# A change to a kernel

A Trainium2 kernel in Tile. Each change is traced through the code before it is run; then its result is given, and at the end why.

## The inputs

From the reference program:

~~~python
D_MODEL = 1024
BATCH = 1
SEQ = 2048
DEPTH = 1
GRID_W = 64
CTX_LEN = 256
D_INNER = 2 * D_MODEL
BRANCH_W = D_INNER // 4
RG_W = BRANCH_W
RG_HEADS = 8
RG_HD = RG_W // RG_HEADS
RG_CONV = 4
RG_C = 8.0
SC_W = BRANCH_W
SC_CONV = 3
FN_W = BRANCH_W
FN_GROUPS = 4
FN_GD = FN_W // FN_GROUPS
SSD_W = BRANCH_W
SSD_HD = 64
SSD_HEADS = SSD_W // SSD_HD
SSD_GROUPS = 2
SSD_STATE = 64
SSD_CONV = 4
SSD_CHUNK = 128
SSD_XBC = SSD_W + 2 * SSD_GROUPS * SSD_STATE
SSD_DT = 2 * SSD_HEADS
CONV4_PAD = (2, 1)
NORM_EPS = 1e-6
COL_WIDTHS = (RG_W, SSD_XBC, SSD_DT, RG_W, SSD_W, SC_W, SC_W, SC_W, SC_W, FN_W, FN_W)
SCAN_COLS = RG_W + SSD_XBC + SSD_DT
IN_COLS = sum(COL_WIDTHS)
kernel_name = "hybrid_rglru_conv_fourier_ssd_block"
_first_inputs = setup_inputs
_narrow_inputs = setup_inputs
~~~

The reference program's inputs, by name, type and shape:

~~~text
x: float32 [1, 2048, 1024]
c: float32 [1, 1024]
ctx: float32 [1, 256, 1024]
c_ctx: float32 [1024]
ada_w: float32 [1, 1024, 3072]
ada_b: float32 [1, 3072]
norm_w: float32 [1, 1024]
w_in: float32 [1, 1024, 5392]
w_out: float32 [1, 2048, 1024]
rg_conv_w: float32 [1, 4, 512]
rg_conv_b: float32 [1, 512]
rg_gate_a_w: float32 [1, 2, 8, 64, 64]
rg_gate_a_b: float32 [1, 2, 512]
rg_gate_x_w: float32 [1, 2, 8, 64, 64]
rg_gate_x_b: float32 [1, 2, 512]
rg_lambda: float32 [1, 2, 512]
sc_conv_w: float32 [1, 3, 512]
ssd_conv_w: float32 [1, 4, 768]
ssd_conv_b: float32 [1, 768]
ssd_dt_bias: float32 [1, 2, 8]
ssd_a_log: float32 [1, 2, 8]
ssd_d: float32 [1, 8]
ssd_norm_w: float32 [1, 512]
final_norm_w: float32 [1024]
~~~

## The kernel

This version passes the check below. Parts that the changes do not touch are left out, as marked.

~~~python
from contextlib import ExitStack
import numpy as np
import concourse.bass as bass
import concourse.tile as tile
from concourse import mybir
F32 = mybir.dt.float32
F32R = mybir.dt.float32r
BF16 = mybir.dt.bfloat16
AF = mybir.ActivationFunctionType
ALU = mybir.AluOpType
MUL, ADD, SUB, MIN, MAX = ALU.mult, ALU.add, ALU.subtract, ALU.min, ALU.max
T = 2048
TC = 256
D = 1024
EPS = 1e-6
NF = 258
C_NW, C_ADA, C_RGW, C_RGB = 0, 8, 24, 40
C_GA, C_GX, C_LAM, C_SCW = 44, 52, 60, 68
C_SSW, C_SSB, NCOL = 80, 104, 114
C_SNW = 110
B_RGX, B_XBC, B_RGG, B_SCB, B_SCC, B_SCX, B_SCG, B_FNG = 0, 4, 10, 14, 18, 22, 26, 30
NAMES = ["x", "ctx", "cc", "ada", "adag", "adabg", "cols", "wblk", "wz", "wfT", "wout",
         "gw", "dtb", "alog", "ssdd", "fnw",
         "ident", "maskf", "maskb", "ftab", "ctab", "alt"]
def constants():
    k = {}
    k["ident"] = np.eye(128, dtype=np.float32)
    r = np.arange(128)
    k["maskf"] = (r[None, :] >= r[:, None]).astype(np.float32)
# ... lines 30 to 38 left out
    for par in range(2):
        for w in range(4):
# ... lines 41 to 44 left out
            si[ph % 1024 == 0] = 0.0
            tabs.append(np.stack([co, si]).astype(np.float32))
    k["ctab"] = np.ascontiguousarray(np.stack(tabs).reshape(8, 2, 128, 2, NF).transpose(3, 0, 1, 2, 4))
    k["alt"] = np.where(f % 2 == 0, 1.0, -1.0).astype(np.float32)[None]
    return k
def fn_order():
    p0 = [g * 128 + k for g in range(4) for k in range(64)]
    q0 = [g * 128 + (64 if k == 0 else 128 - k) for g in range(4) for k in range(64)]
    return np.array(p0 + q0)
def layout(x, c, ctx, c_ctx, ada_w, ada_b, norm_w, w_in, w_out, rg_conv_w, rg_conv_b, rg_gate_a_w, rg_gate_a_b,
           rg_gate_x_w, rg_gate_x_b, rg_lambda, sc_conv_w, ssd_conv_w, ssd_conv_b, ssd_dt_bias, ssd_a_log, ssd_d,
           ssd_norm_w, final_norm_w):
    a = {}
    ca = np.ascontiguousarray
    a["x"] = ca(x[0])
    a["ctx"] = ca(ctx[0])
    a["cc"] = ca(np.stack([c[0].reshape(8, 128).T, c_ctx.reshape(8, 128).T], -1))
    a["ada"] = ca(ada_w[0][:, :2048].reshape(4, 2, 128, 2048).transpose(0, 2, 1, 3))
    a["adag"] = ca(ada_w[0][:, 2048:].reshape(8, 128, 1024))
    a["adabg"] = ca(ada_b[0][None, 2048:])
    def col(v):
        return v.reshape(-1, 128).T
    parts = [col(norm_w[0]), col(ada_b[0][:2048])]
    parts += [col(rg_conv_w[0][k]) for k in range(4)] + [col(rg_conv_b[0])]
# ... lines 69 to 71 left out
    parts += [col(ssd_conv_w[0][k]) for k in range(4)] + [col(ssd_conv_b[0]), col(ssd_norm_w[0])]
    a["cols"] = ca(np.concatenate(parts, 1))
    w = w_in[0]
    rgx, xbc, dtc = w[:, 0:512], w[:, 512:1280], w[:, 1280:1296]
    rgg, z = w[:, 1296:1808], w[:, 1808:2320]
    scb, scc, scx, scg = (w[:, 2320 + 512 * i:2832 + 512 * i] for i in range(4))
    fnx, fng = w[:, 4368:4880], w[:, 4880:5392]
    perm = fn_order()
    blocks = np.concatenate([rgx, xbc, rgg, scb, scc, scx, scg, fng[:, perm]], 1)
    nb = blocks.shape[1] // 128
    a["wblk"] = ca(blocks.reshape(8, 128, nb, 128).transpose(2, 1, 0, 3))
    wz = np.concatenate([z[:, :256], dtc, z[:, 256:]], 1)
    a["wz"] = ca(wz.reshape(8, 128, 528))
    a["wfT"] = ca(fnx.reshape(1024, 4, 128).transpose(1, 2, 0))
    wo = w_out[0]
    wo = np.concatenate([wo[:1024], wo[1024:1536][perm], wo[1536:]], 0)
    a["wout"] = ca(wo.reshape(16, 128, 1024))
    gw = np.zeros((128, 2, 2, 4, 128), np.float32)
    for d in range(2):
        for j, g in enumerate((rg_gate_a_w, rg_gate_x_w)):
            for hd in range(8):
                b, o = hd // 2, 64 * (hd % 2)
                gw[o:o + 64, d, j, b, o:o + 64] = g[0, d, hd]
    a["gw"] = gw
    a["dtb"] = ca(ssd_dt_bias[0].reshape(1, 16))
    a["alog"] = ca(ssd_a_log[0].reshape(1, 16))
    a["ssdd"] = ca(ssd_d[0].reshape(1, 8))
# ... lines 99 to 101 left out
def build(tc, A, out):
# ... lines 103 to 105 left out
    def pool_of(name, side=None, bufs=1):
        return tc.tile_pool(name=name, bufs=bufs, side=side, reuse_waits="tile")
    def f32(ap):
        return ap.bitcast(F32)
    def ld(dst, src):
        return nc.sync.dma_start(out=dst, in_=src)
    st = ld
    def copy_hi(dst, src):
        act.activation(dst, src, AF.Copy)
    def mm3(ps, wh, wl, xh, xl, start, stop):
        pe.matmul(ps, wh, xh, start=start, stop=False)
        pe.matmul(ps, wh, xl, start=False, stop=False)
        pe.matmul(ps, wl, xh, start=False, stop=stop)
    def softplus(pl, x, n, dst, scale_in=1.0, tag=None, bufs=None):
        t = [pl.tile([128, n], F32, name=f"sp{i}", tag=tag or f"sp{i}", bufs=bufs) for i in range(4)]
        y, e, s, p = t
        dve.tensor_scalar(y, x, scale_in, None, MUL)
        dve.scalar_tensor_tensor(e, y, -1.0, y, MUL, MAX)
        act.activation(e, e, AF.Exp, scale=-1.0)
        dve.tensor_scalar(s, e, 2.0, None, ADD)
        dve.reciprocal(s, s)
# ... lines 127 to 132 left out
        dve.tensor_scalar(y, y, 0.0, None, MAX)
        dve.scalar_tensor_tensor(dst, p, 2.0, y, MUL, ADD)
    es = ExitStack()
    cst = es.enter_context(pool_of("cst", left))
    hp = es.enter_context(pool_of("hp", left))
    ps = es.enter_context(tc.tile_pool(name="ps", bufs=1, space=bass.MemoryType.PSUM))
    dr = es.enter_context(tc.tile_pool(name="dr", bufs=1, space=bass.MemoryType.DRAM))
    def bank(tag):
        return ps.tile([128, 512], F32, name="ps_" + tag, tag=tag, bufs=2)
    nbank = [0]
    def mbank(four):
        nbank[0] += 1
        return bank("tr" if four and nbank[0] % 2 else "mm")
    def H16(name, dt=F32R, shape=(8, 512)):
        return hp.tile([128, *shape], dt, name=name, tag="H16", bufs=8)
    def one(name):
        return cst.tile([128, 1], F32, name=name, tag=name, bufs=4)
    ident = cst.tile([128, 128], F32, name="ident")
    cols = cst.tile([128, NCOL], F32, name="cols")
    cc = cst.tile([128, 8, 2], F32, name="cc")
    sil = cst.tile([128, 8, 2], F32, name="sil")
    ld(cc, A["cc"])
    ld(cols, A["cols"])
    ld(ident, A["ident"])
    th0 = cst.tile([128, 8, 2], F32, name="th0")
    act.activation(th0, cc, AF.Tanh, scale=0.5)
    dve.scalar_tensor_tensor(sil, th0, 1.0, cc, ADD, MUL)
    dve.tensor_scalar(sil, sil, 0.5, None, MUL)
    mhalf = cst.tile([128, 1], F32, name="mhalf")
    dve.memset(mhalf, -0.5)
    ssw = cst.tile([128, 30], F32, name="ssw")
    dve.tensor_scalar(ssw, cols[:, C_SSW:C_SSW + 30], 0.5, None, MUL)
    scw = cst.tile([128, 12], F32, name="scw")
    dve.tensor_scalar(scw, cols[:, C_SCW:C_SCW + 12], 0.5, None, MUL)
    gsc = cst.tile([128, 16], F32, name="gsc")
    dve.tensor_scalar(gsc, cols[:, C_GA:C_GA + 16], 0.5, None, MUL)
    wpe = ExitStack()
    wp = wpe.enter_context(pool_of("wp", left))
    def split(hi, lo, raw, eng):
        copy_hi(hi, raw)
        eng.tensor_tensor(lo, raw, f32(hi), SUB)
    wcount = [0]
    def wload(b):
        i = wcount[0] % 2
        wcount[0] += 1
        hi = wp.tile([128, 8, 128], F32R, name="whi", tag=f"whi{i}")
        lo = wp.tile([128, 8, 128], F32R, name="wlo", tag=f"wlo{i}")
        for j in range(2):
            raw = wp.tile([128, 4, 128], F32, name="wraw", tag="wraw", bufs=1)
            ld(raw, A["wblk"][b][:, 4 * j:4 * j + 4])
            split(hi[:, 4 * j:4 * j + 4], lo[:, 4 * j:4 * j + 4], raw, (pool, dve)[j])
        return hi, lo
    def proj(w, hh, hl, n=512, four=True):
        p = mbank(four)
        for k in range(8):
            mm3(p[:, :n], w[0][:, k], w[1][:, k], hh[:, k, :], hl[:, k, :], k == 0, k == 7)
        return p
    p1 = ExitStack()
    qw = p1.enter_context(pool_of("qw", right))
    q1 = p1.enter_context(pool_of("q1", right))
    qe = p1.enter_context(pool_of("qe", right))
    def xload(src):
        xt = q1.tile([128, 1024], F32, name="xt", tag="xt", bufs=4)
        ld(xt, src)
        return xt
    def norm_rows(xt):
        junk = q1.tile([128, 1024], BF16, name="junk")
        ss, rs = one("ss"), one("rs")
        act.activation(junk, xt, AF.Square, accum_out=ss)
        dve.tensor_scalar(rs, ss, 1.0 / D, EPS, MUL, ADD)
        pool.tensor_tensor(rs, rs, mhalf, ALU.pow)
        dve.tensor_scalar(xt, xt, rs, None, MUL)
        return xt
    sil4 = cst.tile([128, 8, 4], F32R, name="sil4")
    copy_hi(sil4[:, :, 0:2], sil)
    dve.tensor_tensor(sil4[:, :, 2:4], sil, f32(sil4[:, :, 0:2]), SUB)
    aps = [bank("ba"), bank("bb"), bank("ba"), bank("bb")]
    ars = [H16(f"adar{q}", F32, (2, 2048)) for q in range(4)]
    for q in range(4):
        for j in range(2):
            ld(ars[q][:, j], A["ada"][q, :, j])
    for q in range(4):
        ar = ars[q]
        ah, al = H16(f"adah{q}", F32R, (2, 2048)), H16(f"adal{q}", F32R, (2, 2048))
        for j in range(2):
            split(ah[:, j], al[:, j], ar[:, j], dve)
        for j in range(2):
            k = 2 * q + j
            for n in range(4):
                c = slice(512 * n, 512 * (n + 1))
                pe.matmul(aps[n][0:4, :], sil4[:, k], ah[:, j, c], start=(k == 0), stop=False)
                pe.matmul(aps[n][0:2, :], sil4[:, k, 0:2], al[:, j, c], start=False, stop=(k == 7))
    xcs = [norm_rows(xload(A["ctx"][128 * j:128 * (j + 1), :])) for j in range(2)]
    arow = hp.tile([4, 2048], F32, name="arow", tag="H16", bufs=8)
    for n in range(4):
        if n % 2:
            act.activation(arow[:, 512 * n:512 * (n + 1)], aps[n][0:4, :], AF.Copy)
        else:
            dve.tensor_copy(arow[:, 512 * n:512 * (n + 1)], aps[n][0:4, :])
    apt = bank("ba")
    for j in range(16):
        pe.transpose(apt[:, 4 * j:4 * j + 4], arow[:, 128 * j:128 * (j + 1)], ident[0:4, 0:4])
    mod = cst.tile([128, 2, 16], F32, name="mod")
    for who in range(2):
        av = apt[:, 0:64].rearrange("p (j w) -> p w j", w=4)
        dve.tensor_tensor(mod[:, who], av[:, who], cols[:, C_ADA:C_ADA + 16], ADD)
        dve.tensor_tensor(mod[:, who], mod[:, who], av[:, 2 + who], ADD)
        dve.scalar_tensor_tensor(mod[:, who, 8:16], mod[:, who, 8:16], 1.0, cols[:, C_NW:C_NW + 8], ADD, MUL)
    def to_h(xts, who, hi, lo):
        n = 128 * len(xts)
        for k in range(8):
            tp = bank("tr")
            for j, xt in enumerate(xts):
                pe.transpose(tp[:, 128 * j:128 * (j + 1)], xt[:, 128 * k:128 * (k + 1)], ident)
            sc, sh = mod[:, who, 8 + k:9 + k], mod[:, who, k:k + 1]
            act.activation(hi[:, k, :], tp[:, :n], AF.Identity, bias=sh, scale=sc)
            hr = q1.tile([128, 512], F32, name="hr", tag="hr", bufs=2)
            dve.tensor_scalar(hr[:, :n], tp[:, :n], sc, sh, MUL, ADD)
            (pool, dve)[k % 2].tensor_tensor(lo[:, k, :], hr[:, :n], f32(hi[:, k, :]), SUB)
    raw_d = [dr.tile([128, T + 3], F32, name=f"raw_d{i}") for i in range(4)]
    rawc_d = [dr.tile([128, TC + 3], F32, name=f"rawc_d{i}") for i in range(4)]
    zero = cst.tile([128, 3], F32, name="zero")
    dve.memset(zero, 0.0)
    u_d = [dr.tile([128, T], F32, name=f"u_d{i}") for i in range(4)]
    xsb_d = [dr.tile([4, 128, 640], F32, name=f"xsb_d{i}") for i in range(4)]
    xsbc_d = dr.tile([2, 128, 640], F32, name="xsbc_d")
    bt_d = dr.tile([128, T], F32, name="bt_d")
    ct_d = dr.tile([128, T], F32, name="ct_d")
    z_d = [dr.tile([128, 512], F32, name=f"z_d{i}") for i in range(16)]
    ycat = [dr.tile([16, 128, 512], F32, name=f"ycat{i}") for i in range(4)]
    yfn_d = [dr.tile([128, T], F32, name=f"yfn_d{i}") for i in range(4)]
    hf_d = [dr.tile([128, T], F32, name=f"hf_d{i}") for i in range(4)]
    gate_d = dr.tile([1, 1024], F32, name="gate_d")
    cst_d = [dr.tile([128, 128], F32, name=f"cst_d{d}") for d in range(2)]
    hb_d = [dr.tile([128, 256], F32, name=f"hb_d{i}") for i in range(16)]
    def conv_silu(pl, b, projs, n, emit, nb=3):
        wc = [ssw[:, 6 * k + b:6 * k + b + 1] for k in range(4)]
        bc = ssw[:, 24 + b:25 + b]
        prev = None
        nt = len(projs)
        def finish(i, raw):
            u = pl.tile([128, n], F32, name="cu", tag="cu", bufs=nb)
            th = pl.tile([128, n], F32, name="cth", tag="cth", bufs=(nb + 1) // 2)
            act.activation(u[:, :n], raw[:, 2:2 + n], AF.Identity, bias=bc, scale=wc[2])
            for k in (0, 1, 3):
                dve.scalar_tensor_tensor(u[:, :n], raw[:, k:k + n], wc[k], u[:, :n], MUL, ADD)
            act.activation(th[:, :n], u[:, :n], AF.Tanh)
            dve.scalar_tensor_tensor(u[:, :n], th[:, :n], 1.0, u[:, :n], ADD, MUL)
            emit(i, u)
        for i, pf in enumerate(projs):
            p = pf()
            raw = pl.tile([128, n + 3], F32, name="craw", tag="craw", bufs=nb)
            act.activation(raw[:, 2:2 + n], p[:, :n], AF.Copy)
            if i == 0:
                pool.memset(raw[:, 0:2], 0.0)
            else:
                dve.tensor_copy(raw[:, 0:2], prev[:, n:n + 2])
                dve.tensor_copy(prev[:, n + 2:n + 3], raw[:, 2:3])
                finish(i - 1, prev)
            if i == nt - 1:
                pool.memset(raw[:, n + 2:n + 3], 0.0)
                finish(i, raw)
            prev = raw
    def xbc_emit(pl, b, ctx):
        m = 2 if ctx else 4
        def emit(tt, u):
            if not ctx and b >= 4:
                st((bt_d, ct_d)[b - 4][:, 512 * tt:512 * tt + 512], u)
            if b == 5:
                return
            tp = bank("bb" if ctx else "tr")
            for j in range(m):
                pe.transpose(tp[:, 128 * j:128 * (j + 1)], u[:, 128 * j:128 * (j + 1)], ident)
            tv = pl.tile([128, 128 * m], F32, name="tv", tag="tv", bufs=1 if ctx else 2)
            dve.tensor_copy(tv[:, :128 * m], tp[:, :128 * m])
            dst = xsbc_d if ctx else xsb_d[tt]
            st(dst[:, :, 128 * b:128 * (b + 1)].rearrange("c t n -> t c n"),
               tv[:, :128 * m].rearrange("t (c n) -> t c n", n=128))
        return emit
    hc = H16("hc", F32R, (2, 8, 256))
    hch, hcl = hc[:, 0], hc[:, 1]
    to_h(xcs, 1, hch, hcl)
    def pad(blk):
        st(raw_d[blk][:, 0:2], zero[:, 0:2])
        st(raw_d[blk][:, T + 2:T + 3], zero[:, 0:1])
        st(rawc_d[blk][:, 0:2], zero[:, 0:2])
        st(rawc_d[blk][:, TC + 2:TC + 3], zero[:, 0:1])
    def rgx(w, blk, hh, hl, n, dst):
        p = proj(w, hh, hl, n, False)
        ev = qe.tile([128, 512], F32, name="ev", tag="ev", bufs=2)
        dve.tensor_copy(ev[:, :n], p[:, :n])
        st(dst, ev[:, :n])
    h_hi, h_lo = [], []
    def make_h(tt):
        xts = [norm_rows(xload(A["x"][512 * tt + 128 * j:512 * tt + 128 * (j + 1), :])) for j in range(4)]
        h_hi.append(H16(f"h_hi{tt}"))
        h_lo.append(H16(f"h_lo{tt}"))
        to_h(xts, 0, h_hi[tt], h_lo[tt])
    def rgx_main(tt, blk, w):
        rgx(w, blk, h_hi[tt], h_lo[tt], 512, raw_d[blk][:, 2 + 512 * tt:514 + 512 * tt])
    def rgx_ctx(blk, w):
        rgx(w, blk, hch, hcl, TC, rawc_d[blk][:, 2:TC + 2])
    wr = []
    for b in range(3):
        hi = qw.tile([128, 8, 128], F32R, name="whi", tag="whi", bufs=3)
        lo = qw.tile([128, 8, 128], F32R, name="wlo", tag="wlo", bufs=3)
        raw = q1.tile([128, 8, 128], F32, name="wraw", tag="xt", bufs=4)
        ld(raw, A["wblk"][b])
        split(hi, lo, raw, pool)
        wr.append((hi, lo))
    rgx_ctx(0, wr[0])
    rgx_ctx(1, wr[1])
    dtw = q1.tile([128, 2, 8, 16], F32R, name="dtw")
    dtf = q1.tile([128, 8, 16], F32, name="dtf")
    ld(dtf, A["wz"][:, :, 256:272].rearrange("k p n -> p k n"))
    split(dtw[:, 0], dtw[:, 1], dtf, pool)
    dtr = cst.tile([128, 18, 16], F32, name="dtr")
    p = bank("mm")
    for k in range(8):
        mm3(p[0:16, :TC], dtw[:, 0, k], dtw[:, 1, k], hch[:, k], hcl[:, k], k == 0, k == 7)
    ev = qe.tile([128, 512], F32, name="ev", tag="ev", bufs=2)
    dve.tensor_copy(ev[0:16, :TC], p[0:16, :TC])
    p = bank("tr")
    for c in range(2):
        pe.transpose(p[:, 16 * c:16 * c + 16], ev[0:16, 128 * c:128 * c + 128], ident[0:16, 0:16])
    dve.tensor_copy(dtr[:, 0:2], p[:, 0:32].rearrange("p (c q) -> p c q", c=2))
    make_h(0)
    with pool_of("qc", right) as qc:
        def xbc_ctx(b):
            w = wload(B_XBC + b)
            conv_silu(qc, b, [lambda: proj(w, hch, hcl, TC, False)], TC, xbc_emit(qc, b, True), 1)
        rgx_ctx(2, wr[2])
        rgx_ctx(3, wload(3))
        rgx_main(0, 0, wr[0])
        make_h(1)
        rgx_main(0, 1, wr[1])
        xbc_ctx(0)
        rgx_main(0, 2, wr[2])
        xbc_ctx(1)
        rgx_main(1, 0, wr[0])
        make_h(2)
        rgx_main(1, 1, wr[1])
        xbc_ctx(2)
        rgx_main(1, 2, wr[2])
        xbc_ctx(3)
        xbc_ctx(4)
        rgx_main(2, 0, wr[0])
    for blk in range(4):
        pad(blk)
    make_h(3)
    rgx_main(2, 1, wr[1])
    rgx_main(2, 2, wr[2])
    for blk in range(3):
        rgx_main(3, blk, wr[blk])
    w = wload(3)
    for tt in range(4):
        rgx_main(tt, 3, w)
    p1.close()
    spl = cst.tile([128, 8], F32, name="spl")
    softplus(cst, cols[:, C_LAM:C_LAM + 8], 8, spl, -1.0)
    lam = cst.tile([128, 2, 8], F32, name="lam")
    for i, m in enumerate((-4.0, 4.0)):
        dve.tensor_scalar(lam[:, i], spl, m, None, MUL)
    rgp = ExitStack()
    rg = rgp.enter_context(pool_of("rg", right))
    NR = 512
    def r2(name):
        return rg.tile([128, 2, NR + 4], F32, name=name, tag=name, bufs=2 if name in ("r_u", "r_e") else 1)
    def rg_pair(us, n):
        u, e2 = r2("r_u"), r2("r_e")
        al = slice(us[0][1], us[-1][1] + 1)
        for blk, d, g, src, conv, keep, init in us:
            if conv:
                ld(e2[:, d, :n + 3], src)
                wc = [cols[:, C_RGW + 4 * k + blk:C_RGW + 4 * k + blk + 1] for k in range(4)]
                dve.tensor_scalar(u[:, d, :n], e2[:, d, 2:2 + n], wc[2], cols[:, C_RGB + blk:C_RGB + blk + 1], MUL, ADD)
                for k in (0, 1, 3):
                    dve.scalar_tensor_tensor(u[:, d, :n], e2[:, d, k:k + n], wc[k], u[:, d, :n], MUL, ADD)
                if keep is not None:
                    st(keep, u[:, d, :n])
            else:
                ld(u[:, d, :n], src)
        ua = u[:, al, :n]
        uh = rg.tile([128, 2, NR], F32R, name="uh", tag="uh", bufs=1)
        ul = rg.tile([128, 2, NR], F32R, name="ul", tag="ul", bufs=1)
# ... lines 418 to 437 left out
        act.activation(ea, ea, AF.Sqrt, scale=1.0 / 16)
        for blk, d, *_ in us:
            (dve, pool)[d].tensor_tensor(v[:, d, :n], v[:, d, :n], e2[:, d, :n], MUL)
        for blk, d, g, src, conv, keep, init in us:
# ... lines 442 to 445 left out
    def rg_gates(blk, d):
        g = r2("r_u")[:, 0, 0:256].rearrange("p (j n) -> p j n", j=2)
        ld(g, A["gw"][:, d, :, blk])
        gh = rg.tile([128, 2, 128], F32R, name="gh", tag=f"gh{d}")
        gl = rg.tile([128, 2, 128], F32R, name="gl", tag=f"gl{d}")
        split(gh, gl, g, pool)
        return gh, gl
    hs = cst.tile([128, 2, 4], F32, name="hs")
    dve.memset(hs, 0.0)
    NU = T // NR
    for blk in range(4):
# ... lines 457 to 459 left out
        for i in range(NU):
            us, spans = [], []
            for d, t in enumerate((i, NU - 1 - i)):
                s = slice(NR * t, NR * t + NR)
                spans.append(s)
                if 2 * i < NU:
                    us.append((blk, d, gts[d], raw_d[blk][:, NR * t:NR * t + NR + 3], True, u_d[blk][:, s], init[d]))
                else:
                    us.append((blk, d, gts[d], u_d[blk][:, s], False, None, init[d]))
            v, spare = rg_pair(us, NR)
            if 2 * i >= NU:
                for d in range(2):
                    ld(spare[:, d, :NR], hf_d[blk][:, spans[d]])
                pool.tensor_tensor(v[:, :, :NR], v[:, :, :NR], spare[:, :, :NR], ADD)
            for d in range(2):
                st(hf_d[blk][:, spans[d]], v[:, d, :NR])
    rgp.close()
    with pool_of("qz", left) as qz:
        for half in range(2):
            wzs = []
            i = (wcount[0] + half) % 2
            wh3, wl3 = (wp.tile([128, 3, 264], F32R, name=f"wz_{n}", tag=f"w{n}{i}") for n in ("hi", "lo"))
            for k in range(8):
                if k < 3:
                    raw = wp.tile([128, 264], F32, name="wz_raw", tag="wraw", bufs=1)
                    wh, wl = wh3[:, k], wl3[:, k]
                else:
                    raw = qz.tile([128, 264], F32, name="wz_raw", tag="wz_raw", bufs=3)
                    i = (5 * half + k - 3) % 8
                    wh = qz.tile([128, 264], F32R, name="wz_hi", tag=f"wz_hi{i}")
                    wl = qz.tile([128, 264], F32R, name="wz_lo", tag=f"wz_lo{i}")
                ld(raw, A["wz"][k, :, 264 * half:264 * half + 264])
                split(wh, wl, raw, (pool, dve)[k % 2])
                wzs.append((wh, wl))
            for b in range(16):
                hh, hl = h_hi[b // 4], h_lo[b // 4]
                s = slice(128 * (b % 4), 128 * (b % 4) + 128)
                zp = mbank(True)
                for k in range(8):
                    mm3(zp[:, :264], hh[:, k, s], hl[:, k, s], *wzs[k], k == 0, k == 7)
                zt = qz.tile([128, 256], F32, name="zt", tag="zt", bufs=1)
                o = 8 * half
                act.activation(zt, zp[:, o:o + 256], AF.Copy)
                dve.tensor_copy(dtr[:, 2 + b, o:o + 8], zp[:, 256 * (1 - half):256 * (1 - half) + 8])
                st(z_d[b][:, 256 * half:256 * half + 256], zt)
    with pool_of("q2", left) as q2:
        for b in range(6):
            w = wload(B_XBC + b)
            conv_silu(q2, b, [lambda tt=tt: proj(w, h_hi[tt], h_lo[tt], 512, False) for tt in range(4)], 512, xbc_emit(q2, b, False))
    def c16(t):
        return t.rearrange("p (c q) -> p c q", q=16)
    def c28(t):
        return t.rearrange("p (c d h) -> p c d h", d=2, h=8)
    def bc(ap, n):
        return ap[:, :, None].to_broadcast([128, 8, n])
    def h64(t):
        return t.rearrange("p (h q) -> p h q", q=64)
    PK = {n: slice(288 * i, 288 * i + 288) for i, n in enumerate(("dt", "cs", "wgt", "ecs"))}
    PK["dec"] = slice(1152, 1152 + 144)
    NPK = 1296
    def dec_of(pk):
        return pk[:, PK["dec"]].rearrange("p (c d h) -> p c d h", d=2, h=4)
    def weigh(xw, xs, w):
        pool.tensor_tensor(h64(xw), h64(xs[:, 0:512]), bc(w, 64), MUL)
        return xw
    def states(xs, xw):
        p = bank("ba")
        for g in range(2):
            pe.matmul(p[64 * g:64 * g + 64, 0:256], xs[:, 512 + 64 * g:576 + 64 * g], xw[:, 256 * g:256 * g + 256],
                      start=True, stop=True)
        return p
    def advance(new, old, p, dec):
        dve.tensor_tensor(h64(new), h64(old), dec[:, :, None].to_broadcast([128, 4, 64]), MUL)
        dve.tensor_tensor(new, new, p[:, 0:256], ADD)
    pk_d = dr.tile([128, NPK], F32, name="pk_d")
    hf0_d = dr.tile([128, 256], F32, name="hf0_d")
    with pool_of("sp", right) as sp:
        maskf = sp.tile([128, 128], F32, name="maskf")
        maskb = sp.tile([128, 128], F32, name="maskb")
        ld(maskf, A["maskf"])
        ld(maskb, A["maskb"])
        rowb = sp.tile([128, 32], F32, name="rowb")
        ld(rowb[:, 0:16], A["dtb"].partition_broadcast(128))
        ld(rowb[:, 16:32], A["alog"].partition_broadcast(128))
        def t1(name):
            return sp.tile([128, 288], F32, name=name, tag="t1", bufs=8)
        pk = sp.tile([128, NPK], F32, name="pk")
# ... lines 547 to 578 left out
        def step(src, c, d, cur):
            xs = sp.tile([128, 640], F32, name="xs", tag="xs", bufs=3)
            ld(xs, src)
            xw = sp.tile([128, 512], F32, name="xw", tag="xw", bufs=3)
            p = states(xs, weigh(xw, xs, c28(wgt)[:, c, d]))
            nxt = sp.tile([128, 256], F32, name="hst", tag="hst", bufs=3)
            if cur is None:
                dve.tensor_copy(nxt, p[:, 0:256])
            else:
                advance(nxt, cur, p, dec_of(pk)[:, c, d])
            return nxt
        for n in range(2):
            s = slice(512 * n, 512 * (n + 1))
            p = bank("bb")
            for k in range(8):
                g3 = [sp.tile([128, 512], t, name=f"gst{i}", tag=f"gst{i}", bufs=2 if i == 0 else 1)
# ... lines 595 to 598 left out
            gr = sp.tile([1, 512], F32, name="gr", tag="gr")
# ... lines 600 to 609 left out
    zsp = [dr.tile([8, 128, n], F32, name=f"zsp{n}") for n in (260, 256)]
    znd = dr.tile([1, 260], F32, name="znd")
    f4 = ExitStack()
    fo = f4.enter_context(pool_of("fo", right))
    ft = fo.tile([128, 129], F32, name="ft")
    ld(ft, A["ftab"])
    for kind in range(2):
# ... lines 617 to 619 left out
        for k in range(8):
            wt = fo.tile([128, 4, 128], F32, name="wft", tag="wft", bufs=2)
# ... lines 622 to 626 left out
            wh.append(fo.tile([128, 260], F32R, name="wfh", tag=f"wfh{k}"))
            wl.append(fo.tile([128, 260], F32R, name="wfl", tag=f"wfl{k}"))
# ... lines 629 to 632 left out
        for par in range(2):
            for w in range(4):
# ... lines 635 to 638 left out
                for kh in range(2):
                    ks = slice(4 * kh, 4 * kh + 4)
                    f = fo.tile([128, 4, 128], F32, name="fold", tag="f", bufs=2)
                    fl = fo.tile([128, 4, 128], F32, name="foldl", tag="fl", bufs=1)
# ... lines 643 to 655 left out
                    fh = fo.tile([128, 4, 128], F32R, name="fh", tag="fh", bufs=2)
                    fr = fo.tile([128, 4, 128], F32R, name="fr", tag="fr", bufs=2)
# ... lines 658 to 663 left out
                zt = fo.tile([128, 260], F32, name="zt", tag="zt", bufs=2)
                act.activation(zt[:, :nk], zps[:, :nk], AF.Copy)
                st(zsp[kind][4 * par + w], zt[:, :nk])
        if kind == 0:
# ... lines 668 to 672 left out
            zt = fo.tile([128, 260], F32, name="zt", tag="zt", bufs=2)
# ... lines 674 to 677 left out
    altf = fz.tile([1, 2 * NF], F32, name="altf")
    ld(altf, A["alt"])
    alt = fz.tile([1, 2 * NF], F32R, name="alt")
    copy_hi(alt, altf)
    znf = fz.tile([1, 260], F32, name="znf")
    ld(znf, znd)
    zn = fz.tile([1, 2, 260], F32R, name="zn")
    split(zn[:, 0], zn[:, 1], znf, dve)
    def e1(name, parts=128):
        return fz.tile([128, NF], F32, name=name, tag="e1", bufs=12)
    for ft_ in range(2):
        acc = {}
        for kind in range(2):
            nk = 260 if kind == 0 else 256
            for par in range(2):
                units = [0, 1] + ([2] if kind == 0 else [])
                pp = [bank(t) for t in ("ba", "bb", ("ba", "bb")[par])[:len(units)]]
                for w in range(4):
                    i = 4 * par + w
                    zr = fz.tile([128, nk], F32, name="zr", tag="zr", bufs=2)
                    ld(zr, zsp[kind][i])
                    zz = fz.tile([128, 2, nk], F32R, name="zz", tag="zz", bufs=3)
                    split(zz[:, 0], zz[:, 1], zr, dve)
                    cr = fz.tile([128, NF], F32, name="cr", tag="cr", bufs=2)
                    ld(cr, A["ctab"][ft_, i, kind])
                    ct = fz.tile([128, 2, NF], F32R, name="ct", tag="ct", bufs=3)
# ... lines 704 to 724 left out
        lo1 = 1 if ft_ == 0 else 0
        def put(dst, t, m, fwd_at, n, lo=0):
            st(dst[:, fwd_at:fwd_at + n - lo], t[:m, lo:n])
        for un in range(2):
# ... lines 729 to 734 left out
            P, Q = yfn_d[un], yfn_d[2 + un]
# ... lines 736 to 766 left out
        for g in range(4):
            Q = yfn_d[2 + g // 2]
# ... lines 769 to 779 left out
    maskf = sd.tile([128, 128], F32, name="maskf2")
    maskb = sd.tile([128, 128], F32, name="maskb2")
    ld(maskf, A["maskf"])
    ld(maskb, A["maskb"])
    pk = sd.tile([128, 3, 256], F32, name="pk2")
# ... lines 785 to 787 left out
    wdec = sd.tile([128, 192], F32, name="wdec")
# ... lines 789 to 792 left out
    dskip = sd.tile([128, 8], F32, name="dskip")
    ld(dskip, A["ssdd"].partition_broadcast(128))
    def d2(name, shape=(512,), tag=None, bufs=1):
        return sd.tile([128, *shape], F32, name=name, tag=tag or name, bufs=bufs)
    def hin_of(c):
        t = sd.tile([128, 512], F32, name="hin", tag="hin", bufs=2)
        ld(t[:, 256:512], hb_d[c])
        return t
# ... lines 801 to 803 left out
    def ssd_head(c):
        hin = hins[c]
        xs = sd.tile([128, 640], F32, name="xs", tag="xs", bufs=2)
        ld(xs, xsb_d[c // 4][c % 4])
        bt = sd.tile([128, 128], F32, name="bt", tag="bt", bufs=1)
        ld(bt, bt_d[:, 128 * c:128 * (c + 1)])
        ct = sd.tile([128, 2, 128], F32, name="cct", tag="cct", bufs=1)
        for i in range(2):
            ld(ct[64 * i:64 * i + 64], ct_d[:, 128 * c:128 * (c + 1)].rearrange("(g p) t -> p g t", g=2))
        ch, cl = (sd.tile([128, 2, 128], F32R, name=n, tag=n) for n in ("ch", "cl"))
# ... lines 814 to 828 left out
        for g in range(2):
# ... lines 830 to 832 left out
            hs = sd.tile([128, 512], F32R, name="hs", tag="hs")
# ... lines 834 to 844 left out
        for g in range(2):
            hd = slice(4 * g, 4 * g + 4)
            cs2 = []
            for d in range(2):
                ci = sd.tile([128, 4, 128], F32, name="ci", tag="ci", bufs=3)
# ... lines 850 to 875 left out
        act.activation(tz, z, AF.Tanh, scale=0.5)
# ... lines 877 to 884 left out
        tp = bank("bb")
# ... lines 886 to 891 left out
    def ssd_chunk(c):
        if c == 0:
            ssd_head(0)
        if c < 15:
            ssd_head(c + 1)
        ssd_tail(c)
    NEARLY = 2
# ... lines 899 to 902 left out
    def gate(p, pl):
        tg = pl.tile([128, 512], F32, name="tg", tag="tg", bufs=2)
        act.activation(tg, p, AF.Tanh, scale=0.5)
        dve.scalar_tensor_tensor(tg, tg, 1.0, p, ADD, MUL)
        return tg
    def scv(name):
        return q3.tile([128, 512], F32, name=name, tag="scv", bufs=6)
# ... lines 910 to 912 left out
        for tt in range(4):
# ... lines 914 to 919 left out
        for tt in range(4):
# ... lines 921 to 930 left out
        for tt in range(4):
# ... lines 932 to 934 left out
        for tt in range(4):
# ... lines 936 to 939 left out
    def rggate(blk):
        w = wload(B_RGG + blk)
        for tt in range(4):
            y = scv("gy")
            ld(y, hf_d[blk][:, 512 * tt:512 * (tt + 1)])
            p = proj(w, h_hi[tt], h_lo[tt])
            sg = gate(p, q3)
            pool.tensor_tensor(y, y, sg, MUL)
            st(ycat[tt][blk], y)
    for cb in range(4):
        shortconv(cb)
    for blk in range(4):
        rggate(blk)
    p3.close()
    wo_hi, wo_lo = [], []
    def oproj(b, op_, q, yr, yhl):
        tt, o = b // 4, 128 * (b % 4)
        ld(yr, ycat[tt][4 * q:4 * q + 4, :, o:o + 128].rearrange("b c t -> c b t"))
        split(yhl[:, 0], yhl[:, 1], yr, dve)
        for j in range(4):
            for n in range(2):
                s = slice(512 * n, 512 * (n + 1))
                pe.matmul(op_[n], yhl[:, 0, j], wo_hi[q][:, j, s], start=(q == 0 and j == 0), stop=False)
                pe.matmul(op_[n], yhl[:, 0, j], wo_lo[q][:, j, s], start=False, stop=False)
                pe.matmul(op_[n], yhl[:, 1, j], wo_hi[q][:, j, s], start=False, stop=(q == 3 and j == 3))
    with pool_of("qr", left) as qr, pool_of("q5", left) as q5:
        def fngate(w, j, tt):
            y = q5.tile([128, 512], F32, name="gy", tag="gy", bufs=2)
            ld(y, yfn_d[j][:, 512 * tt:512 * (tt + 1)])
            p = proj(w, h_hi[tt], h_lo[tt])
            sg = gate(p, q5)
            pool.tensor_tensor(y, y, sg, MUL)
            st(ycat[tt][8 + j], y)
        for j in range(3):
# ... lines 974 to 977 left out
        free = wcount[0] % 2
        for tt in range(4):
            fngate(w, 3, tt)
            hi, lo = H16(f"wo_hi{tt}", F32R, (4, 1024)), H16(f"wo_lo{tt}", F32R, (4, 1024))
            for j in range(4):
                if (4 * tt + j) % 3 < 2:
                    r = qr.tile([128, 1024], F32, name="wo_raw", tag="wo_raw", bufs=2)
                else:
                    r = wp.tile([128, 1024], F32, name="wo_raw", tag=f"wlo{free}")
                ld(r, A["wout"][4 * tt + j])
                if tt < 3:
                    split(hi[:, j], lo[:, j], r, dve)
                else:
                    nw = cols[:, C_SNW + j:C_SNW + j + 1]
                    act.activation(hi[:, j], r, AF.Copy, scale=nw)
                    dve.scalar_tensor_tensor(lo[:, j], r, nw, f32(hi[:, j]), MUL, SUB)
            wo_hi.append(hi)
            wo_lo.append(lo)
        op0 = [bank("mm"), bank("tr")]
        for q in range(4):
            yr = wp.tile([128, 4, 128], F32, name="oyr", tag="wraw", bufs=1)
            yhl = wp.tile([128, 2, 4, 128], F32R, name="oyhl",
                          tag=(f"whi{free}", f"whi{1 - free}", f"wlo{1 - free}", f"whi{free}")[q])
            oproj(0, op0, q, yr, yhl)
    wpe.close()
    with pool_of("qy", right) as qy, pool_of("q6", left) as q6:
        fnw = q6.tile([128, 1024], F32, name="fnw")
        ld(fnw, A["fnw"].partition_broadcast(128))
        gate_b = q6.tile([128, 1024], F32, name="gate_b")
        ld(gate_b, gate_d.partition_broadcast(128))
        for b in range(16):
            if b + NEARLY < 16:
                ssd_chunk(b + NEARLY)
            op_ = op0 if b == 0 else [bank("mm"), bank("tr")]
            xr = q6.tile([128, 1024], F32, name="xr", tag="xr", bufs=2)
            ld(xr, A["x"][128 * b:128 * (b + 1), :])
            for q in range(4 if b else 0):
                yr = qy.tile([128, 4, 128], F32, name="oyr", tag="oyr", bufs=3)
                yhl = qy.tile([128, 2, 4, 128], F32R, name="oyhl", tag="oyhl", bufs=2)
                oproj(b, op_, q, yr, yhl)
            ss = cst.tile([128, 2], F32, name="ss2", tag="ss2", bufs=4)
# ... lines 1019 to 1031 left out
def kernel(**inputs):
    import concourse.bacc as _bacc
    from concourse.bass_utils import run_bass_kernel_spmd as _run
    arrays = layout(**{k: np.asarray(v) for k, v in inputs.items()})
    nc = _bacc.Bacc("TRN2", target_bir_lowering=False, num_devices=1)
    aps = {n: nc.dram_tensor(n, arrays[n].shape, mybir.dt.from_np(arrays[n].dtype), kind="ExternalInput").ap()
           for n in NAMES}
    out = nc.dram_tensor("out", (T, D), F32, kind="ExternalOutput").ap()
    with tile.TileContext(nc, schedule_with_timeline_sim=True) as tc:
        build(tc, aps, out)
    r = _run(nc, [{n: arrays[n] for n in NAMES}], core_ids=[0])
    return r.results[0]["out"].reshape(1, T, D)
~~~

## The check

Each version is built for the chip and then run in the instruction-level simulator with its race detector on. The run must end, and the outputs must be finite and agree with the reference within bounds. A version can fail by a data race, a semaphore race, a deadlock, NaN or inf, wrong values, a read of memory that it has not written, or a refusal by the build. The simulator fills memory that was never written with NaN and refuses most reads of bytes that still belong to an earlier tile. Tile gives a tile its slot at its first write; tiles of one tag take their slots in the order in which the code first writes them, while other ready work may be reordered; a deadlock over slots is found when the kernel is built. The race detector takes semaphore waits and drains, with what follows from them, as order. Queue order serves between TensorE's matmuls and transposes, except in the row-tile case below; on another engine it does not order a compute instruction's write after an earlier compute instruction's read, whatever the distance. It also counts as data races, when nothing orders them, two engines on one PSUM bank and 32-partition quadrant, reads included; two matmuls from different row tiles of one tiling mode into one bank and quadrant; and two Pool instructions in which different Q7 cores both read or both write the same 16 partitions, the cores being counted from each operand's start partition. A wait on an engine's compute instruction covers its earlier compute instructions. Most reads of SBUF or PSUM bytes last written under another tensor's name are refused, padding included.

## Change 1, to the kernel above

~~~diff
--- before.py
+++ after.py
@@ -59,7 +59,7 @@
     a["x"] = ca(x[0])
     a["ctx"] = ca(ctx[0])
     a["cc"] = ca(np.stack([c[0].reshape(8, 128).T, c_ctx.reshape(8, 128).T], -1))
-    a["ada"] = ca(ada_w[0][:, :2048].reshape(4, 2, 128, 2048).transpose(0, 2, 1, 3))
+    a["ada"] = ca(ada_w[0][:, :2048].reshape(8, 128, 2, 8, 128).transpose(3, 1, 0, 2, 4).reshape(8, 128, 8, 256))
     a["adag"] = ca(ada_w[0][:, 2048:].reshape(8, 128, 1024))
     a["adabg"] = ca(ada_b[0][None, 2048:])
     def col(v):
@@ -143,8 +143,8 @@
     def mbank(four):
         nbank[0] += 1
         return bank("tr" if four and nbank[0] % 2 else "mm")
-    def H16(name, dt=F32R, shape=(8, 512)):
-        return hp.tile([128, *shape], dt, name=name, tag="H16", bufs=8)
+    def H16(name, slot, dt=F32R, shape=(8, 512)):
+        return hp.tile([128, *shape], dt, name=name, tag=f"H{slot}")
     def one(name):
         return cst.tile([128, 1], F32, name=name, tag=name, bufs=4)
     ident = cst.tile([128, 128], F32, name="ident")
@@ -206,49 +206,48 @@
     sil4 = cst.tile([128, 8, 4], F32R, name="sil4")
     copy_hi(sil4[:, :, 0:2], sil)
     dve.tensor_tensor(sil4[:, :, 2:4], sil, f32(sil4[:, :, 0:2]), SUB)
-    aps = [bank("ba"), bank("bb"), bank("ba"), bank("bb")]
-    ars = [H16(f"adar{q}", F32, (2, 2048)) for q in range(4)]
-    for q in range(4):
+    adab = cst.tile([128, 8, 2], F32, name="adab")
+    dve.tensor_copy(adab[:, :, 0], cols[:, C_ADA:C_ADA + 8])
+    dve.tensor_scalar(adab[:, :, 1], cols[:, C_ADA + 8:C_ADA + 16], 1.0, None, ADD)
+    apt = bank("bb")
+    mod = [cst.tile([128, 2, 2], F32, name=f"mod{k}") for k in range(8)]
+    def ada_load(ars, k):
+        if k % 2 == 0:
+            ars.append(H16(f"adar{k}", 2 + (k // 2) % 2, F32, (2, 8, 256)))
+        for i in range(2):
+            ld(ars[k // 2][:, k % 2, 4 * i:4 * i + 4], A["ada"][k, :, 4 * i:4 * i + 4])
+    def ada_block(ar, k):
+        hl = H16(f"ada{k}", 4 + k % 3, F32R, (2, 8, 256))
+        pa = bank("ba")
+        for i in range(2):
+            s4 = slice(4 * i, 4 * i + 4)
+            copy_hi(hl[:, 0, s4], ar[:, s4])
+            for j, eng in ((0, dve), (1, pool)):
+                r = slice(4 * i + 3 * j, 4 * i + 3 + j)
+                eng.tensor_tensor(hl[:, 1, r], ar[:, r], f32(hl[:, 0, r]), SUB)
+            for j in range(4 * i, 4 * i + 4):
+                pe.matmul(pa[0:4, :256], sil4[:, j], hl[:, 0, j], start=(j == 0), stop=False)
+            for j in range(4 * i, 4 * i + 4):
+                pe.matmul(pa[0:2, :256], sil4[:, j, 0:2], hl[:, 1, j], start=False, stop=(j == 7))
+        arow = q1.tile([4, 256], F32, name="arow", tag="arow", bufs=2)
+        dve.tensor_copy(arow, pa[0:4, :256])
         for j in range(2):
-            ld(ars[q][:, j], A["ada"][q, :, j])
-    for q in range(4):
-        ar = ars[q]
-        ah, al = H16(f"adah{q}", F32R, (2, 2048)), H16(f"adal{q}", F32R, (2, 2048))
-        for j in range(2):
-            split(ah[:, j], al[:, j], ar[:, j], dve)
-        for j in range(2):
-            k = 2 * q + j
-            for n in range(4):
-                c = slice(512 * n, 512 * (n + 1))
-                pe.matmul(aps[n][0:4, :], sil4[:, k], ah[:, j, c], start=(k == 0), stop=False)
-                pe.matmul(aps[n][0:2, :], sil4[:, k, 0:2], al[:, j, c], start=False, stop=(k == 7))
-    xcs = [norm_rows(xload(A["ctx"][128 * j:128 * (j + 1), :])) for j in range(2)]
-    arow = hp.tile([4, 2048], F32, name="arow", tag="H16", bufs=8)
-    for n in range(4):
-        if n % 2:
-            act.activation(arow[:, 512 * n:512 * (n + 1)], aps[n][0:4, :], AF.Copy)
-        else:
-            dve.tensor_copy(arow[:, 512 * n:512 * (n + 1)], aps[n][0:4, :])
-    apt = bank("ba")
-    for j in range(16):
-        pe.transpose(apt[:, 4 * j:4 * j + 4], arow[:, 128 * j:128 * (j + 1)], ident[0:4, 0:4])
-    mod = cst.tile([128, 2, 16], F32, name="mod")
-    for who in range(2):
-        av = apt[:, 0:64].rearrange("p (j w) -> p w j", w=4)
-        dve.tensor_tensor(mod[:, who], av[:, who], cols[:, C_ADA:C_ADA + 16], ADD)
-        dve.tensor_tensor(mod[:, who], mod[:, who], av[:, 2 + who], ADD)
-        dve.scalar_tensor_tensor(mod[:, who, 8:16], mod[:, who, 8:16], 1.0, cols[:, C_NW:C_NW + 8], ADD, MUL)
-    def to_h(xts, who, hi, lo):
+            pe.transpose(apt[:, 8 * k + 4 * j:8 * k + 4 * j + 4], arow[:, 128 * j:128 * (j + 1)], ident[0:4, 0:4])
+        av = apt[:, 8 * k:8 * k + 8].rearrange("p (j w) -> p w j", w=4)
+        m = mod[k]
+        dve.tensor_tensor(m, av[:, 0:2], adab[:, k, None, :].to_broadcast([128, 2, 2]), ADD)
+        dve.tensor_tensor(m, m, av[:, 2:4], ADD)
+        dve.tensor_scalar(m[:, :, 1], m[:, :, 1], cols[:, C_NW + k:C_NW + k + 1], None, MUL)
+    def to_h(xts, who, hi, lo, k):
         n = 128 * len(xts)
-        for k in range(8):
-            tp = bank("tr")
-            for j, xt in enumerate(xts):
-                pe.transpose(tp[:, 128 * j:128 * (j + 1)], xt[:, 128 * k:128 * (k + 1)], ident)
-            sc, sh = mod[:, who, 8 + k:9 + k], mod[:, who, k:k + 1]
-            act.activation(hi[:, k, :], tp[:, :n], AF.Identity, bias=sh, scale=sc)
-            hr = q1.tile([128, 512], F32, name="hr", tag="hr", bufs=2)
-            dve.tensor_scalar(hr[:, :n], tp[:, :n], sc, sh, MUL, ADD)
-            (pool, dve)[k % 2].tensor_tensor(lo[:, k, :], hr[:, :n], f32(hi[:, k, :]), SUB)
+        tp = bank("tr")
+        for j, xt in enumerate(xts):
+            pe.transpose(tp[:, 128 * j:128 * (j + 1)], xt[:, 128 * k:128 * (k + 1)], ident)
+        sc, sh = mod[k][:, who, 1:2], mod[k][:, who, 0:1]
+        act.activation(hi[:, k, :], tp[:, :n], AF.Identity, bias=sh, scale=sc)
+        hr = q1.tile([128, 512], F32, name="hr", tag="hr", bufs=2)
+        dve.tensor_scalar(hr[:, :n], tp[:, :n], sc, sh, MUL, ADD)
+        (pool, dve)[k % 2].tensor_tensor(lo[:, k, :], hr[:, :n], f32(hi[:, k, :]), SUB)
     raw_d = [dr.tile([128, T + 3], F32, name=f"raw_d{i}") for i in range(4)]
     rawc_d = [dr.tile([128, TC + 3], F32, name=f"rawc_d{i}") for i in range(4)]
     zero = cst.tile([128, 3], F32, name="zero")
@@ -309,37 +308,61 @@
             st(dst[:, :, 128 * b:128 * (b + 1)].rearrange("c t n -> t c n"),
                tv[:, :128 * m].rearrange("t (c n) -> t c n", n=128))
         return emit
-    hc = H16("hc", F32R, (2, 8, 256))
-    hch, hcl = hc[:, 0], hc[:, 1]
-    to_h(xcs, 1, hch, hcl)
     def pad(blk):
         st(raw_d[blk][:, 0:2], zero[:, 0:2])
         st(raw_d[blk][:, T + 2:T + 3], zero[:, 0:1])
         st(rawc_d[blk][:, 0:2], zero[:, 0:2])
         st(rawc_d[blk][:, TC + 2:TC + 3], zero[:, 0:1])
-    def rgx(w, blk, hh, hl, n, dst):
-        p = proj(w, hh, hl, n, False)
+    def rgx_out(p, n, dst):
         ev = qe.tile([128, 512], F32, name="ev", tag="ev", bufs=2)
         dve.tensor_copy(ev[:, :n], p[:, :n])
         st(dst, ev[:, :n])
+    def rgx(w, blk, hh, hl, n, dst):
+        rgx_out(proj(w, hh, hl, n, False), n, dst)
     h_hi, h_lo = [], []
-    def make_h(tt):
-        xts = [norm_rows(xload(A["x"][512 * tt + 128 * j:512 * tt + 128 * (j + 1), :])) for j in range(4)]
-        h_hi.append(H16(f"h_hi{tt}"))
-        h_lo.append(H16(f"h_lo{tt}"))
-        to_h(xts, 0, h_hi[tt], h_lo[tt])
+    def x_of(tt):
+        return [xload(A["x"][512 * tt + 128 * j:512 * tt + 128 * (j + 1), :]) for j in range(4)]
+    def make_h(tt, xts=None):
+        h_hi.append(H16(f"h_hi{tt}", 2 * tt))
+        h_lo.append(H16(f"h_lo{tt}", 2 * tt + 1))
+        if xts is None:
+            xts = [norm_rows(t) for t in x_of(tt)]
+            for k in range(8):
+                to_h(xts, 0, h_hi[tt], h_lo[tt], k)
+    def raw_at(tt, blk):
+        return raw_d[blk][:, 2 + 512 * tt:514 + 512 * tt]
     def rgx_main(tt, blk, w):
-        rgx(w, blk, h_hi[tt], h_lo[tt], 512, raw_d[blk][:, 2 + 512 * tt:514 + 512 * tt])
+        rgx(w, blk, h_hi[tt], h_lo[tt], 512, raw_at(tt, blk))
     def rgx_ctx(blk, w):
         rgx(w, blk, hch, hcl, TC, rawc_d[blk][:, 2:TC + 2])
-    wr = []
+    ars, wr = [], []
+    ada_load(ars, 0)
+    x0 = x_of(0)
+    wraw = H16("wraw", 7, F32, (3, 8, 128))
+    for k in range(1, 8):
+        ada_load(ars, k)
+        if k <= 3:
+            ld(wraw[:, k - 1], A["wblk"][k - 1])
+    for t in x0:
+        norm_rows(t)
+    make_h(0, x0)
     for b in range(3):
-        hi = qw.tile([128, 8, 128], F32R, name="whi", tag="whi", bufs=3)
-        lo = qw.tile([128, 8, 128], F32R, name="wlo", tag="wlo", bufs=3)
-        raw = q1.tile([128, 8, 128], F32, name="wraw", tag="xt", bufs=4)
-        ld(raw, A["wblk"][b])
-        split(hi, lo, raw, pool)
-        wr.append((hi, lo))
+        wr.append(tuple(qw.tile([128, 8, 128], F32R, name=n, tag=n, bufs=3) for n in ("whi", "wlo")))
+    acc = [bank("mm"), bank("mm"), bank("bb")]
+    for k in range(8):
+        ada_block(ars[k // 2][:, k % 2], k)
+        to_h(x0, 0, h_hi[0], h_lo[0], k)
+        for b in range(3 if k == 0 else 0):
+            split(*wr[b], wraw[:, b], pool)
+        for b in range(3):
+            mm3(acc[b], wr[b][0][:, k], wr[b][1][:, k], h_hi[0][:, k], h_lo[0][:, k], k == 0, k == 7)
+    for b in range(3):
+        rgx_out(acc[b], 512, raw_at(0, b))
+    hc = H16("hc", 7, F32R, (2, 8, 256))
+    hch, hcl = hc[:, 0], hc[:, 1]
+    xcs = [norm_rows(xload(A["ctx"][128 * j:128 * (j + 1), :])) for j in range(2)]
+    for k in range(8):
+        to_h(xcs, 1, hch, hcl, k)
     rgx_ctx(0, wr[0])
     rgx_ctx(1, wr[1])
     dtw = q1.tile([128, 2, 8, 16], F32R, name="dtw")
@@ -356,31 +379,27 @@
     for c in range(2):
         pe.transpose(p[:, 16 * c:16 * c + 16], ev[0:16, 128 * c:128 * c + 128], ident[0:16, 0:16])
     dve.tensor_copy(dtr[:, 0:2], p[:, 0:32].rearrange("p (c q) -> p c q", c=2))
-    make_h(0)
+    make_h(1)
     with pool_of("qc", right) as qc:
         def xbc_ctx(b):
             w = wload(B_XBC + b)
             conv_silu(qc, b, [lambda: proj(w, hch, hcl, TC, False)], TC, xbc_emit(qc, b, True), 1)
         rgx_ctx(2, wr[2])
         rgx_ctx(3, wload(3))
-        rgx_main(0, 0, wr[0])
-        make_h(1)
-        rgx_main(0, 1, wr[1])
+        rgx_main(1, 0, wr[0])
         xbc_ctx(0)
-        rgx_main(0, 2, wr[2])
+        rgx_main(1, 1, wr[1])
+        make_h(2)
         xbc_ctx(1)
-        rgx_main(1, 0, wr[0])
-        make_h(2)
-        rgx_main(1, 1, wr[1])
+        rgx_main(1, 2, wr[2])
         xbc_ctx(2)
-        rgx_main(1, 2, wr[2])
         xbc_ctx(3)
+        rgx_main(2, 0, wr[0])
         xbc_ctx(4)
-        rgx_main(2, 0, wr[0])
+        rgx_main(2, 1, wr[1])
     for blk in range(4):
         pad(blk)
     make_h(3)
-    rgx_main(2, 1, wr[1])
     rgx_main(2, 2, wr[2])
     for blk in range(3):
         rgx_main(3, blk, wr[blk])
@@ -497,11 +516,11 @@
                 zp = mbank(True)
                 for k in range(8):
                     mm3(zp[:, :264], hh[:, k, s], hl[:, k, s], *wzs[k], k == 0, k == 7)
-                zt = qz.tile([128, 256], F32, name="zt", tag="zt", bufs=1)
+                zt = qz.tile([128, 264], F32, name="zt", tag="zt", bufs=2)
                 o = 8 * half
-                act.activation(zt, zp[:, o:o + 256], AF.Copy)
-                dve.tensor_copy(dtr[:, 2 + b, o:o + 8], zp[:, 256 * (1 - half):256 * (1 - half) + 8])
-                st(z_d[b][:, 256 * half:256 * half + 256], zt)
+                act.activation(zt, zp[:, 0:264], AF.Copy)
+                pool.tensor_copy(dtr[:, 2 + b, o:o + 8], zt[:, 256 * (1 - half):256 * (1 - half) + 8])
+                st(z_d[b][:, 256 * half:256 * half + 256], zt[:, o:o + 256])
     with pool_of("q2", left) as q2:
         for b in range(6):
             w = wload(B_XBC + b)
@@ -978,7 +997,7 @@
         free = wcount[0] % 2
         for tt in range(4):
             fngate(w, 3, tt)
-            hi, lo = H16(f"wo_hi{tt}", F32R, (4, 1024)), H16(f"wo_lo{tt}", F32R, (4, 1024))
+            hi, lo = H16(f"wo_hi{tt}", 2 * tt, F32R, (4, 1024)), H16(f"wo_lo{tt}", 2 * tt + 1, F32R, (4, 1024))
             for j in range(4):
                 if (4 * tt + j) % 3 < 2:
                     r = qr.tile([128, 1024], F32, name="wo_raw", tag="wo_raw", bufs=2)
~~~

### Trace

1. The diff, hunk by hunk.
- `layout`: `a["ada"]` becomes `(8, 128, 8, 256)`.
- `H16`: takes a `slot`; eight tags `H0`..`H7` replace one tag with `bufs=8`.
- The ada stage: `adab`, eight `mod[k]` tiles in `cst`, `apt` on tag `bb`, `pa` on `ba`, `arow` moved to `q1`; `to_h` does one `k`.
- `make_h`, `rgx_out`, `x_of`, `raw_at`; a fused loop with `acc` on `mm`, `mm`, `bb`; `wraw` on `H7`; `hc` on `H7` later.
- The `qc` section: the `rgx_main` calls are reordered.
- The `qz` loop: `zt` is 264 wide with `bufs=2`, and Pool copies into `dtr`.
- `wo_hi`/`wo_lo`: explicit slots `2 * tt` and `2 * tt + 1`.

2. Layout. Does `A["ada"][k]` hold the right columns? `reshape(8, 128, 2, 8, 128)` gives (row chunk, p, shift/scale, k, column). `transpose(3, 1, 0, 2, 4)` gives (k, p, row chunk, shift/scale, column). So `ada[k, p, j]` holds 128 shift and then 128 scale columns of model block k, for contraction row 128j+p. `ada_load` fills `[:, k % 2, 4 * i:4 * i + 4]` for i = 0 and 1: all eight chunks. The index closes.

3. Slots over time, with one buffer per tag since `hp` has `bufs=1`.
- H0, H1: `h_hi0`, `h_lo0`.
- H2: `adar0` (k=0,1), `adar4` (k=4,5), `h_hi1`. H3: `adar2`, `adar6`, `h_lo1`.
- H4: `ada0`, `ada3`, `ada6`, `h_hi2`. H5: `ada1`, `ada4`, `ada7`, `h_lo2`. H6: `ada2`, `ada5`, `h_hi3`.
- H7: `wraw`, `hc`, `h_lo3`.

Question: `ada_load(ars, 4)` is written before any `ada_block`, so does its wait for `adar0` close a cycle? It needs the readers in `ada_block` 0 and 1. These need `adar0`, `sil4`, `adab`, `ident`, H4, H5 and `pa`. The x rows and all three `wraw` loads come ahead of it (`if k <= 3`), so even a stalled SP queue has delivered all that `to_h`, the weight split and the accumulating matmuls of k=0 and 1 read. `adar6` likewise needs only blocks 2 and 3. No cycle.

4. `ada_block`, first trip. `copy_hi(hl[:, 0, s4], ar[:, s4])` is [128,4,256]. With i=0 the subtractions cover `r` = 0:3 on DVE and 3:4 on Pool; with i=1 they cover 4:7 and 7:8. Every low chunk is written before its matmul. Pool touches SBUF only.

The `pa` matmuls: `start` only at j=0 on the high part, rows 0:4; all others have `start=False`, and `stop` comes at the low j=7. Does the two-row output disturb bits? The Trainium skill, on PSUM, states that a write without the first flag adds wherever the bit is set, and bits go by quadrant and column. Rows 0:2 are inside the first matmul's four rows, and none of the later ones clears. Sums are right.

5. `arow` takes `pa[0:4, :256]`, all written. Two transposes place it at `apt` columns 8k..8k+7; k=7 ends at column 63. `av` is (p, w, j). `av[:, 0:2]` is [128,2,2], and the broadcast `adab[:, k, None, :]` matches it. `adab` holds the shift bias and the scale bias plus one. `av[:, 2:4]` adds the low part of `sil`. Then `m[:, :, 1]` is multiplied by the norm weight: the old formula. Each DVE add has one PSUM input only.

6. `apt` stays live for eight blocks while PE writes block k+1 and DVE reads block k in the same bank. Is that a bank conflict? The dependency tracker orders any same-bank pair of two engines within one tensor, so the accesses are serialised. A later transpose clears bits but not data, as the Trainium skill's PSUM page says of `first_mm`, and nothing accumulates in `apt`.

7. PSUM slots: `mm` has two buffers for `acc[0]` and `acc[1]`; `bb` has `apt` and `acc[2]`; `ba` rotates `pa`; `tr` rotates `tp`. Inside the loop nothing else asks for `mm` or `bb`. `rgx_out` then frees all three. The first later `mm` user is `rgx_ctx(0, wr[0])`; the first later `bb` user is `xbc_emit` for ctx. No slot deadlock.

8. The fused loop. k=0: `to_h` writes `hi[:, 0]` and `lo[:, 0]`, the three splits fill `wr`, then `mm3(..., k == 0, k == 7)`. k=4: block 4 uses `ars[2][:, 0]` and H5. k=7: the last `mm3` stops the groups. `acc[b]` is [128,512], as is `h_hi[0][:, k]`. `make_h(0, x0)` only creates tiles, since `xts` is given, and the loop supplies all eight `to_h` calls. For tt=1..3 the loop sits under `if xts is None`, so all eight run. `x0` fills the four `xt` slots until k=7; the context loads come afterwards.

9. Coverage of `raw_d`: tt=0 blocks 0-2 come from `acc`. tt=1 blocks 0-2 are in the `qc` section. tt=2 has 0 and 1 there, and 2 after it; tt=3 has 0-2; block 3 comes from the last loop. All sixteen are written. `hc` is last read in `xbc_ctx(4)`, before `make_h(3)` takes H7.

10. `wo_hi` for tt takes H(2tt), where `h_hi[tt]` lived. `fngate(w, 3, tt)` comes just before in the same trip, and later trips read only higher tt. Lines 974 to 977 are left out; the printed loop is consistent.

11. `zt`: the product fills columns 0:264 and the copy reads just those. Half 0: dt at 256:264, z at 0:256. Half 1: dt at 0:8, z at 8:264. The Pool copy reads SBUF, not PSUM, on full partitions, so its cores keep their own ranges.

12. Space, in the `qc` section. `hp` 131072, `wp` 18432, `qw` 24576, `qe` 4096. `q1`: 16384 + 2048 + 4096 + 2048 (`arow`) + 1024 + 512 = 26112. `qc`: 1024 + 1024 + 1056 + 1024 = 4128. `cst`, at 32-byte rounding of the printed tiles, about 3744. Sum 212160. The Trainium skill gives about 208 KiB usable, 212992. That leaves several hundred bytes: tight, but inside on the printed lines. `qz` adds 1088 bytes where the right-hand pools are closed.

13. Weighing: layout, slots, banks and coverage close. The riskiest new access is the early load of `adar4` into H2; it is closed by blocks 0 and 1 needing nothing loaded behind it. The thin SBUF margin is the remaining doubt. The forecast is a pass.

Verdict before the run: it passes the check (chance of passing: 84 in 100).

### Result

The version passed the check.

## Why change 1 passed

A near version read memory that it had not written, or went out of bounds:

~~~text
RuntimeError: Attempt to read data for sbuf tensor whi_246 (id: 53) accessed memory that's uninitialized
~~~

From that version to this one:

~~~diff
--- before.py
+++ after.py
@@ -353,6 +353,6 @@
         ada_block(ars[k // 2][:, k % 2], k)
         to_h(x0, 0, h_hi[0], h_lo[0], k)
-        if k < 3:
-            split(*wr[k], wraw[:, k], pool)
+        for b in range(3 if k == 0 else 0):
+            split(*wr[b], wraw[:, b], pool)
         for b in range(3):
             mm3(acc[b], wr[b][0][:, k], wr[b][1][:, k], h_hi[0][:, k], h_lo[0][:, k], k == 0, k == 7)
~~~

The place that could most easily break is the fused loop's first trip. There, `mm3(acc[b], wr[b][0][:, k], wr[b][1][:, k], ...)` runs for all three `b` and reads every `whi` and `wlo` pair. The `wr.append(...)` lines only create the tiles; the sole writer before that read is `split(*wr[b], wraw[:, b], pool)`. In this version `for b in range(3 if k == 0 else 0):` stands before the `mm3` loop, so all six tiles are filled on trip k=0. Their source, `wraw[:, b]`, is loaded for b = 0, 1 and 2.

The near version had `if k < 3:` with `split(*wr[k], ...)`. At k=0 it filled only `wr[0]`, while `mm3` with b=1 and b=2 already read `wr[1]` and `wr[2]`. The message names `whi_246` as uninitialized. It does not say which `b` that is; likely it is the `whi` of `wr[1]`, the first unfilled one in code order.

The rule, for most reads, is that a tile's bytes must be written, in the code's order, before they are read: the check states the refusal and the message shows it. Tile orders the accesses that it records; a write placed later cannot serve an earlier read. The near version on a chip: not run.

The trace in hindsight. The forecast was right. Step 8 decided it: "the three splits fill `wr`, then `mm3`" is the order that the near version broke, though the trace gave it half a sentence and step 13 named the `adar4` load as the riskiest access instead. The space total of step 12 recounts to 212160 against about 208 KiB, several hundred bytes spare; the build's success settles that doubt, though `cst` tiles in left-out lines could not be counted. The pass also settles the slot-deadlock question of step 3 and the shared `apt` bank of step 6 for the build and the simulator. Step 10 rested partly on left-out lines, as it said.

To carry over. When a loop is fused so that each trip reads several tiles, check on the first trip that every tile read there has already been written, not just the one indexed by the trip number.
